# A change to a kernel

A Trainium2 kernel in raw Bass. Each change is traced through the code before it is run; then its result is given, and at the end why.

## The inputs

From the reference program:

~~~python
D_MODEL = 1024
BATCH = 1
SEQ = 512
DEPTH = 1
A_GROUPS = 4
A_GROUP_DIM = 128
A_WIDTH = A_GROUPS * A_GROUP_DIM
CHUNK = 128
N_HEADS = 4
HEAD_DIM = 128
B_WIDTH = N_HEADS * HEAD_DIM
KV_LATENT = 256
ROT_DIM = HEAD_DIM // 4
IDX_HEADS = 4
IDX_DIM = 64
IDX_ROT = IDX_DIM // 4
TOPK_MAX = 256
Q_BLOCK = 128
ROPE_THETA = 500000.0
N_BRANCHES = 2
PEER_HEADS = 8
PEER_KEY_DIM = 256
PEER_HALF = PEER_KEY_DIM // 2
N_KEYS = 128
N_EXPERTS = N_KEYS * N_KEYS
PEER_TOPK = 16
PEER_BLOCK = 128
EPS = 1e-6
SPLITS = (A_WIDTH, A_WIDTH, B_WIDTH, KV_LATENT, IDX_HEADS * IDX_DIM, IDX_DIM, IDX_HEADS, N_BRANCHES * D_MODEL)
IN_WIDTH = sum(SPLITS)
SPLIT_OFFSETS = tuple(int(o) for o in np.cumsum(SPLITS)[:-1])
D_MIX = D_MODEL
NEG = -1e30
FORCE = 1e6
F_FLOOR = 1e-30
NSA_HEADS = 8
NSA_KV_GROUPS = 2
NSA_HD = 64
CMP_LEN = 32
CMP_STRIDE = 16
CMP_HID = 256
SEL_BLOCK = 64
SEL_TOPK = 16
SEL_QBLOCK = 32
WINDOW = 512
WIN_QBLOCK = 128
HG_HEADS = 4
HG_DK = 128
HG_DV = 128
HG_CHUNK = 64
def setup_inputs(seed=0):
    out = dict(first_inputs(seed))
    for name, value in second_inputs(seed + 1).items():
        if name != "x":
            out[name + "_2"] = value
    return out
def setup_inputs(seed=0):
    import zlib
    import numpy as np
    out = dict(_drawn_inputs(seed))
    spreads = {}
    factors = {'norm1_g': 2.828,
     'v_norm_g': 7.087,
     'v_norm_b': 7.105,
     'kv_norm_g': 8.0,
     'q_norm_g': 8.0,
     'k_norm_g': 8.0,
     'norm2_g': 15.238,
     'ffn1_norm_2': 6.747,
     'mix_norm_2': 4.979,
     'cmp_pos_k_2': 200.0,
     'cmp_pos_v_2': 200.0,
     'hgrn_out_norm_2': 25.679,
     'ffn2_norm_2': 25.129,
     'final_norm_2': 21.615}
    for name, (base, spread) in spreads.items():
        noise = np.random.default_rng([zlib.crc32(name.encode()), seed]).standard_normal(out[name].shape)
        drawn = base * np.exp(spread * noise) if base else spread * noise
        out[name] = __import__('jax').numpy.asarray(drawn.astype(out[name].dtype))
    for name, factor in factors.items():
        out[name] = (out[name] * factor).astype(out[name].dtype)
    return out
~~~

## The kernel

This version passes the check below. Parts that the changes do not touch are left out, as marked.

~~~python
from contextlib import ExitStack
import concourse.bass as bass
from concourse import mybir
from concourse.alu_op_type import AluOpType as ALU
ACT = mybir.ActivationFunctionType
AX = mybir.AxisListType
F32 = mybir.dt.float32
F32R = mybir.dt.float32r
I32 = mybir.dt.int32
U32 = mybir.dt.uint32
P = 128
SEQ = 512
D = 1024
# ... lines 14 to 17 left out
RING = 4
SPARSE = 128
EXTRA = 16
# ... lines 21 to 23 left out
class Chip:
    def __init__(self, nc, ctx):
        self.nc, self.ctx = nc, ctx
    def sb(self, name, shape, dt=F32):
        return self.ctx.enter_context(self.nc.sbuf_tensor(name, shape, dt, align_bytes=256 if dt == F32R else 32))
    def ps(self, name, shape, dt=F32):
        return self.ctx.enter_context(self.nc.psum_tensor(name, shape, dt))
    def sem(self, name):
        return SEMAPHORES.take(self.nc, name)
class Semaphores:
    def __init__(self):
        self.managers, self.ended, self.zeroed = {}, [], []
    def take(self, nc, name):
        manager = nc.semaphore(name)
        taken = manager.__enter__()
# ... lines 39 to 59 left out
def three_products(pe, out, w_high, w_low, x_high, x_low, first, last, skip=False):
# ... lines 61 to 64 left out
class First:
# ... lines 66 to 70 left out
    def load(self, sp, w):
        sp.dma_start(self.raw[:], w).then_inc(self.landed, 16)
        self.loads += 1
# ... lines 74 to 76 left out
    def begin_low(self, dve):
        dve.wait_ge(self.begun, self.taken + 1)
        dve.tensor_tensor(self.low[:], self.raw[:, :BEGUN], self.high[:].bitcast(F32), ALU.subtract
                          ).then_inc(self.begun_low, 1)
class Gains:
# ... lines 82 to 85 left out
    def load(self, sp, d, names, which):
        for name in names:
            sp.dma_start(self.tile[:, self.names.index(name), :], d[name]).then_inc(self.landed[which], 16)
# ... lines 89 to 98 left out
    def high_part(self, act, kc):
        act.activation(self.hi[:, kc, :], self.hT[:, kc, :], ACT.Copy, scale=self.gain[:, kc:kc + 1]
                       ).then_inc(self.high, 1)
# ... lines 102 to 111 left out
class FirstPanel:
    def __init__(self, c, name, first, hi, lo, high, split, begun=True):
        self.first, self.turn, self.hi, self.lo, self.high, self.split = first, first.loads, hi, lo, high, split
        self.begun, self.size = begun, BEGUN if begun else PIECE
        if begun:
            first.taken += 1
            self.begun_turn, self.sems = first.taken, []
        else:
            self.high_begun, self.low_begun = self.sems = [c.sem(f"{name}_begun"), c.sem(f"{name}_begun_low")]
    def high_part(self, act):
        rest = slice(self.size, PANEL)
        act.wait_ge(self.first.landed, 16 * self.turn)
        if not self.begun:
            act.copy(self.hi[:, :self.size], self.first.raw[:, :self.size]).then_inc(self.high_begun, 1)
        act.copy(self.hi[:, rest], self.first.raw[:, rest]).then_inc(self.high, 1)
# ... lines 127 to 143 left out
    def parts(self, kc):
        cols = slice(kc * P, (kc + 1) * P)
# ... lines 146 to 195 left out
def ffn_stage(nc, first, name, hT, plain, up_w, down_w, norm_g, then_load=None, final=None, spare=None, then_plain=None):
# ... lines 197 to 200 left out
    H = D_FF % P
    LAST = n_hid - 1
    with ExitStack() as ctx:
# ... lines 204 to 216 left out
        HALF = SEQ // 2
# ... lines 218 to 248 left out
        def high_part(act, k):
            if k:
                act.wait_ge(landed[k % R], 16 * loads_of(k))
            if k >= R:
                act.wait_ge(used, k - R + 1)
            act.copy(hi[:, k % R, :], raw_of(k)).then_inc(high, 1)
# ... lines 255 to 264 left out
        with nc.Block(no_gpsimd_drain=then_plain is not None) as block:
# ... lines 266 to 325 left out
            def _(act):
# ... lines 327 to 336 left out
                for j in range(n_hid):
# ... lines 338 to 341 left out
                    rows = slice(0, H if j == LAST else P)
                    act.activation(scaled[rows, j % 2, 0, :], scaled[rows, j % 2, 0, :], ACT.Silu).then_inc(act_done, 1)
# ... lines 344 to 346 left out
                    act.copy(g_hi[rows, j, :], prod[rows, j % 2, :]).then_inc(hid_high, 1)
# ... lines 348 to 481 left out
            def _(pe):
                def up(k):
# ... lines 484 to 537 left out
                for k in range(2, n_up):
                    up(k)
# ... lines 540 to 564 left out
class PanelStream:
    def __init__(self, c, name, w, x_hi, x_lo, result, function, ring=None):
        self.w, self.x_hi, self.x_lo, self.result, self.n = w, x_hi, x_lo, result, w.shape[0]
        self.function = function
        if ring is None:
# ... lines 570 to 573 left out
            self.take_banks(c, name)
# ... lines 575 to 579 left out
        self.high, self.split, self.product, self.active = (
            c.sem(f"{name}_{x}") for x in ("high", "split", "product", "active"))
        self.sems = [*self.landed, *self.stored, self.high, self.split, self.product, self.active]
    def take_banks(self, c, name):
        self.ps = [c.ps(f"{name}_ps{s}", [P, SEQ]) for s in range(2)]
# ... lines 585 to 587 left out
    def load(self, sp, g, k, free=True):
        if free:
            sp.wait_ge(self.split, g * RING + k + 1)
        sp.dma_start(self.raw[k], self.w[bass.ds(g * RING + k, 1)].rearrange("o p f -> p (o f)")
                     ).then_inc(self.landed[k], 16)
    def store(self, sp, g, k):
        sp.wait_ge(self.active, g * RING + k + 1 + 2)
        sp.dma_start(self.result[bass.ds(g * RING + k, 1)].rearrange("o p f -> p (o f)"), self.out[:, k % 2, :]
                     ).then_inc(self.stored[k % 2], 16)
    def sync_groups(self, sp, start, end):
        with sp.Fori(start, end) as g:
            for k in range(RING):
                self.load(sp, g + 1, k)
                self.store(sp, g, k)
# ... lines 602 to 604 left out
    def sync(self, sp):
        self.start_store(sp)
        groups = self.n // RING
        for k in range(RING):
            self.load(sp, 0, k)
        self.sync_groups(sp, 0, groups - 1)
        for k in range(RING):
            self.store(sp, groups - 1, k)
# ... lines 613 to 621 left out
    def high_part(self, act, g, k):
        s = k % RING
        act.wait_ge(self.landed[s], g * 16 + 16 * (k // RING + 1))
        act.wait_ge(self.product, g * RING + (k + 1))
        act.copy(self.hi[:, s, :], self.raw[s]).then_inc(self.high, 1)
# ... lines 627 to 632 stand in the diff
        act.activation(self.out[:, s, :], self.ps[s][:], self.function).then_inc(self.active, 1)
    def low(self, eng, g, k):
        s = k % RING
        eng.wait_ge(self.high, g * RING + (k + 1))
# ... lines 637 to 649 left out
class Attention:
    TURNED, WEIGHED, STORED = 2, 3, 4
    def __init__(self, c, name, units, ident, banks=2, pairs=False):
        self.pairs = pairs
        self.units, self.ident, self.banks = units, ident, banks
        n = len(units)
# ... lines 656 to 670 left out
    def vector(self, dve, beside=None):
        n = len(self.units)
        for i in range(n + self.STORED):
            if i < n:
                u, w = self.units[i], self.units[i]["width"]
# ... lines 676 to 686 left out
            if i >= self.STORED:
                j = i - self.STORED
                dve.wait_ge(self.exped, j + 1)
                u, inverse = self.units[j], self.inverse[:, j:j + 1]
# ... lines 691 to 698 left out
                if u["add"]:
                    dve.wait_ge(self.stored, j)
                    done = dve.scalar_tensor_tensor(u["out"], result, inverse, u["out"], ALU.mult, ALU.add)
                else:
                    done = dve.tensor_scalar(u["out"], result, inverse, None, ALU.mult)
                done.then_inc(self.stored, 1)
    def scalar(self, act, beside=None):
        n = len(self.units)
        for i in range(n + self.TURNED):
            if i >= self.TURNED:
                j = i - self.TURNED
                w = self.units[j]["width"]
                act.wait_ge(self.turned, j + 1)
                if j >= 2:
                    act.wait_ge(self.weighted, j - 1)
                act.copy(self.probsT[:, j % 2, :w], self.t_ps[j % self.banks][:, :w]).then_inc(self.copied, 1)
            if i < n:
                w = self.units[i]["width"]
                act.wait_ge(self.shifted, i + 1)
                if i >= 2:
                    act.wait_ge(self.turned, i - 1)
                act.activation(self.probs[:, i % 2, :w], self.biased[:, i % 2, :w], ACT.Exp, scale=self.units[i]["scale"],
                               bias=self.shift[:, i:i + 1], accum_out=self.total[:, i:i + 1]
                               ).then_inc(self.exped, 1)
            if beside is not None:
                beside(i)
# ... lines 725 to 762 left out
def norm_and_project(nc, first, name, hT, x_hi, x_lo, gain, w, dst, plain, then_load=None, x_landed=None, ring=None,
# ... lines 764 to 766 left out
    with ExitStack() as ctx:
# ... lines 768 to 780 left out
        high, split, product, taken = named = [c.sem(f"{name}_{x}") for x in ("high", "split", "product", "taken")]
# ... lines 782 to 785 left out
        def high_part(act, k):
            if k:
                loads = k // R + min(k % R, 1) + (1 if halves and k == n - 1 else 0)
                act.wait_ge(landed[k % R], 16 * loads)
            if k >= R:
                act.wait_ge(product, k - R + 1)
            act.copy(hi[k % R], raw_of(k)).then_inc(high, 1)
# ... lines 793 to 796 left out
        with nc.Block() as block:
# ... lines 798 to 847 left out
            def _(dve):
# ... lines 849 to 863 left out
                for k in range(n):
                    dve.wait_ge(product, k + 1)
                    dve.tensor_tensor(dst[:, k, :], ps[k % BANKS][:], norm.rstd, ALU.mult
                                      ).then_inc(taken, 1)
# ... lines 868 to 878 left out
            def _(pe):
                for k in range(n):
                    if k:
                        pe.wait_ge(split, k + 1)
                    if k >= BANKS:
                        pe.wait_ge(taken, k - BANKS + 1)
# ... lines 885 to 897 left out
def project_onto(nc, first, name, x_hi, x_lo, w, hT, then_load, plain):
    n, R, BANKS = w.shape[0], RING, 4
    with ExitStack() as ctx:
# ... lines 901 to 906 left out
        high, split, product, taken = named = [c.sem(f"{name}_{x}") for x in ("high", "split", "product", "taken")]
# ... lines 908 to 910 left out
        with nc.Block() as block:
# ... lines 912 to 920 left out
            def _(act):
                def plain_high(k):
                    act.wait_ge(taken, k + 1)
# ... lines 924 to 937 left out
            def _(dve):
# ... lines 939 to 945 left out
                for k in range(n):
# ... lines 947 to 953 left out
                    dve.tensor_tensor(hT[:, k, :], hT[:, k, :], ps[k % BANKS][:], ALU.add).then_inc(taken, 1)
            @block.tensor
            def _(pe):
                for k in range(n):
                    if k:
                        pe.wait_ge(split, k + 1)
                    if k >= BANKS:
                        pe.wait_ge(taken, k - BANKS + 1)
# ... lines 962 to 973 left out
IDX_HEADS = 4
IDX_DIM = 64
TILES = SEQ // P
# ... lines 977 to 982 left out
class Smalls:
    def __init__(self, c):
        self.wsT = c.sb("m1_wsT", [P, A_GROUPS, P])
        self.bs = c.sb("m1_bs", [1, A_GROUPS, P])
# ... lines 987 to 996 left out
    def load(self, sp, d):
        sp.dma_start(self.posi[:], d["positions"].rearrange("a s -> (a s)").partition_broadcast(P)
                     ).then_inc(self.positions, 16)
        sp.dma_start(self.inv[:], d["inv"]).then_inc(self.positions, 16)
        sp.dma_start(self.rot[:], d["rot"]).then_inc(self.landed, 16)
        sp.dma_start(self.gains[:], d["gains"]).then_inc(self.landed, 16)
        sp.dma_start(self.wuk[:], d["wuk"]).then_inc(self.landed, 16)
        sp.dma_start(self.wuv[:], d["wuv"]).then_inc(self.landed, 16)
        sp.dma_start(self.wsT[:], d["wsT"]).then_inc(self.landed, 16)
        sp.dma_start(self.bs[:], d["bs"]).then_inc(self.landed, 16)
        sp.dma_start(self.vg[:], d["vg"].partition_broadcast(P)).then_inc(self.landed, 16)
        sp.dma_start(self.vb[:], d["vb"].partition_broadcast(P)).then_inc(self.landed, 16)
class Gates:
# ... lines 1010 to 1016 left out
        self.high, self.split, self.product, self.evicted = named = [c.sem(f"gs_{x}") for x in (
            "high", "split", "product", "evicted")]
# ... lines 1019 to 1021 left out
    def load(self, sp, k):
        if k == 0:
            self.first.load(sp, self.w[0])
            return
        if k >= 3:
            sp.wait_ge(self.split, k - 1)
        sp.dma_start(self.raw[:, k % 2, :], self.w[k]).then_inc(self.landed[k % 2], 16)
    def high_part(self, act, k):
        if k == 0:
            act.wait_ge(self.first.landed, 16 * self.turn)
        else:
            act.wait_ge(self.landed[k % 2], 16 * ((k + 1) // 2 if k % 2 else k // 2))
        if k >= 2:
            act.wait_ge(self.product, k - 1)
        act.copy(self.hi[:, k % 2, :], self.raw_of(k)).then_inc(self.high, 1)
# ... lines 1037 to 1045 left out
        cols = slice(kc * P, (kc + 1) * P)
        last = three_products(pe, ps[k % 2][:], self.hi[:, k % 2, cols], self.lo[:, k % 2, cols],
                              self.x_hi[:, kc, :], self.x_lo[:, kc, :], kc == 0, kc == KC - 1)
# ... lines 1049 to 1055 left out
    def store(self, sp, stored, k):
        sp.wait_ge(self.evicted, k + 1)
        sp.dma_start(self.result[k], self.out[:, k % 2, :]).then_inc(stored[k % 2], 16)
def prepare_and_select(nc, smalls, gs, gs_stored, proj, kT, vv, wi, ident, select, ya_hi, ya_lo):
    with ExitStack() as ctx:
        c = Chip(nc, ctx)
        ones = c.sb("m1_ones", [P, P])
        wsT, bs, vg, vb, gains = smalls.wsT, smalls.bs, smalls.vg, smalls.vb, smalls.gains
# ... lines 1064 to 1085 left out
        S = {x: c.sem(f"m1_{x}") for x in (
            "const", "twice", "masked", "gelu", "vt", "ln_var", "ln_sd", "vnorm", "seq", "sq", "job", "took", "ms", "root", "rstd",
            "half", "angle", "sines", "normed", "off", "centred", "gated", "low", "z", "relu", "added", "causal", "scored", "copied")}
        small, job, took, seq = smalls.landed, S["job"], S["took"], S["seq"]
        R128, R64 = 0, 1
        units = [(t, h) for t in range(1, TILES) for h in range(IDX_HEADS)]
# ... lines 1092 to 1102 left out
        with nc.Block() as block:
# ... lines 1104 to 1226 left out
            def _(dve):
                done, done_norms = [0], [0]
                def then(instruction):
                    done[0] += 1
                    instruction.then_inc(seq, 1)
                    dve.wait_ge(seq, done[0])
# ... lines 1233 to 1255 left out
                def rope(x, tile, kind, plain=None):
# ... lines 1257 to 1266 left out
                    dve.wait_ge(seq, done[0])
# ... lines 1268 to 1326 left out
                dve.wait_ge(seq, done[0])
# ... lines 1328 to 1396 left out
            def _(pe):
                at = [0]
                def parts(count):
# ... lines 1400 to 1537 left out
def attend_selected(nc, first, proj, kT, vv, select, ident, yb_hi, yb_lo, then_load):
    with ExitStack() as ctx:
# ... lines 1540 to 1551 left out
        LAST = TILES - 1
# ... lines 1553 to 1603 left out
def merge_and_project(nc, first, w_merge, gates, w_o, hT, then_load, ya_hi, ya_lo, yb_hi, yb_lo, m_hi, m_lo, plain):
    n_all, R, G, BANKS = 2 * KC, RING, 3, 4
    POOL_LOWS = KC + 2
    with ExitStack() as ctx:
# ... lines 1608 to 1617 left out
        S = {x: c.sem(f"mg_{x}") for x in ("high", "split0", "early_split", "pool_split", "late_split", "product", "gated", "a", "b",
                                           "merged", "m_high", "m_split", "taken")}
# ... lines 1620 to 1629 left out
        def low_part(eng, k, done):
            eng.wait_ge(S["high"], k + 1)
            eng.tensor_tensor(lo[:, k % R, :], raw_of(k), hi[:, k % R, :].bitcast(F32), ALU.subtract).then_inc(done, 1)
        with nc.Block() as block:
# ... lines 1634 to 1649 left out
            def _(act):
# ... lines 1651 to 1668 left out
                for f in range(KC):
# ... lines 1670 to 1673 left out
                    if 1 <= f <= plain.ahead:
                        act.wait_ge(S["taken"], f)
# ... lines 1676 to 1681 left out
            def _(dve):
# ... lines 1683 to 1700 left out
                for f in range(KC):
# ... lines 1702 to 1708 left out
                    dve.tensor_tensor(hT[:, f, :], hT[:, f, :], ps[f % BANKS][:], ALU.add).then_inc(S["taken"], 1)
            @block.tensor
            def _(pe):
                for n in range(KC):
# ... lines 1713 to 1716 left out
                    for out, y_hi, y_lo, at in ((pa[n % 2], ya_hi, ya_lo, 0), (pb[n % 2], yb_hi, yb_lo, 4)):
                        for i in range(4):
# ... lines 1719 to 1721 left out
                            w_hi, w_lo = panel0.parts(at + i) if n == 0 else (hi[:, n % R, cols], lo[:, n % R, cols])
# ... lines 1723 to 1725 left out
                for f in range(KC):
                    k = KC + f
                    wait_low(pe, k)
                    if f >= BANKS:
                        pe.wait_ge(S["taken"], f - BANKS + 1)
# ... lines 1731 to 1738 left out
def first_mixer(nc, first, gains, x_landed, hT, x_hi, x_lo, s_hi, s_lo, d, then_plain):
    with ExitStack() as ctx:
        ya_hi, ya_lo, yb_hi, yb_lo = s_hi[:, :4, :], s_lo[:, :4, :], s_hi[:, 4:, :], s_lo[:, 4:, :]
        with ExitStack() as inner:
            c = Chip(nc, inner)
# ... lines 1744 to 1752 left out
            with ExitStack() as preparing:
                gs = Gates(Chip(nc, preparing), first, d["w_gates"], x_hi, x_lo, gs_out, d["gates"])
                smalls = Smalls(Chip(nc, preparing))
                def load_smalls_and_gates(sp):
                    gs.load(sp, 0)
                    gs.load(sp, 1)
                    smalls.load(sp, d)
                    gains.load(sp, d, gains.names[1:], 1)
# ... lines 1761 to 1764 left out
            def wait_gates_and_load(sp):
                for s in range(2):
                    sp.wait_ge(gs_stored[s], 16 * gs.n // 2)
                first.load(sp, d["w_merge"][0])
            attend_selected(nc, first, proj, kT, vv, select, ident, yb_hi, yb_lo, wait_gates_and_load)
            SEMAPHORES.end_stage(gs_stored)
        m_hi, m_lo = (Chip(nc, ctx).sb(x, [P, KC, SEQ], F32R) for x in ("m_hi", "m_lo"))
        merge_and_project(nc, first, d["w_merge"], d["gates"], d["w_o"], hT,
                          lambda sp: first.load(sp, d["peer_wq"][0]), ya_hi, ya_lo, yb_hi, yb_lo, m_hi, m_lo, then_plain)
# ... lines 1774 to 1779 left out
def route_tokens(nc, stream, units, qT, keys, keys_landed, iota, packed, chosen, parted):
    with ExitStack() as ctx:
        c = Chip(nc, ctx)
# ... lines 1783 to 1792 left out
        half = c.sb("rt_half", [P, 2, PEER_HEADS, PEER_TOPK], U32)
        halff = c.sb("rt_halff", [P, 2, PEER_HEADS, PEER_TOPK])
        found = c.sb("rt_found", [P, PEER_HEADS, PEER_TOPK, PEER_TOPK])
        result = c.sb("rt_result", [P, 3, PEER_HEADS, PEER_TOPK])
        total = c.sb("rt_total", [P, PEER_HEADS])
# ... lines 1798 to 1806 stand in the diff
                                           "exped", "resulted", "turned", "stored", "listed")}
        with nc.Block() as block:
            @block.sync
# ... lines 1810 to 1816 stand in the diff
                stream.start_low(pool)
                pool.memset(ident[:], 0.0).then_inc(S["const"], 1)
                pool.wait_ge(S["const"], 1)
                pool.affine_select(out=ident[:], in_=ident[:], compare_op=ALU.not_equal, fill=1.0, base=0,
                                   pattern=[[-1, P]], channel_multiplier=1).then_inc(S["const"], 1)
# ... lines 1822 to 1825 left out
                for n in range(units + 2):
                    stream.low(pool, 0, n)
            @block.tensor
            def _(pe):
# ... lines 1830 to 1847 left out
                stream.start_tensor(pe)
                score(0)
                for t in range(TILES):
                    if t + 1 < TILES:
                        score(t + 1)
                    for n in range(share):
                        if t >= 1 and n == TURN_AT:
                            turn(t - 1)
                        if t == TILES - 1 and n == share - 1:
                            turn(t)
                        stream.tensor(pe, 0, t * share + n)
            @block.scalar
            def _(act):
# ... lines 1861 to 1871 left out
                stream.start_high(act)
                for t in range(TILES):
                    if t + 1 < TILES:
                        copy_scores(t + 1)
                    for n in range(share):
                        if t >= 1 and n == EXPS_AT:
                            exps(t - 1)
                        if t == 3 and n == TURN_AT:
                            act.wait_ge(S["listed"], 2)
                            each = SLOTS // PARTS
                            for part in range(PARTS):
                                act.dma_start(chosen[part * EXTRA:(part + 1) * EXTRA, :, SLOTS:],
# ... lines 1884 to 1890 stand in the diff
                def all_of(instructions):
                    for instruction in instructions:
                        done[0] += 1
                        instruction.then_inc(S["seq"], 1)
                    dve.wait_ge(S["seq"], done[0])
# ... lines 1896 to 1926 left out
                for t in range(TILES):
# ... lines 1928 to 1937 left out
                    if t == 2:
                        list_chosen(1, EXTRA, listed)
# ... lines 1940 to 1965 left out
def build_routing(nc, stream, done, iota, packed, routing, load_ahead, ahead):
    B, DEEP = 4, 3
    BLOCK = TOKENS
    per_block = BLOCK // B
# ... lines 1970 to 1977 stand in the diff
        c = Chip(nc, ctx)
        rows_hot = ahead.route[:, 1].rearrange("p b s -> p (b s)").rearrange("p (k b n) -> p k b n", k=DEEP, b=B)
        gate_parts = ahead.prod
        gate_high, gate_low = gate_parts[:, 0, :], gate_parts[:, 1, :]
# ... lines 1982 to 1989 stand in the diff
        hot_shape, both_shape = [P, B, N_KEYS], [P, B, 2, N_KEYS]
        with nc.Block() as block:
            @block.vector
            def _(dve):
                gates = packed[:, 2, SPARSE:]
                dve.tensor_copy(gate_high.bitcast(F32R), gates).then_inc(S["parts"], 1)
                dve.wait_ge(S["parts"], 1)
                dve.tensor_tensor(gate_low, gates, gate_high, ALU.subtract).then_inc(S["parts"], 1)
# ... lines 1998 to 2024 stand in the diff
                ahead.vector(dve, stream)
            @block.gpsimd
            def _(pool):
                for k in range(done + 2, stream.n):
                    stream.low(pool, 0, k)
            @block.tensor
# ... lines 2031 to 2040 stand in the diff
                                         cols_hot[:, k, b].rearrange("p h n -> p (h n)"), start=True, stop=True)
                    last.then_inc(S["product"], 1)
                for p in range(panels):
                    stream.tensor(pe, 0, done + p)
                    for n in steps_behind(p):
                        step(n)
            @block.scalar
# ... lines 2048 to 2075 stand in the diff
                    act.wait_ge(stored[o], 16 * (n_blocks // 2))
            @block.sync
# ... lines 2078 to 2083 stand in the diff
                load_ahead(sp)
                for k in range(RING):
                    stream.store(sp, groups - 1, k)
                ahead.wait_first(sp)
    SEMAPHORES.end_stage(S.values())
class Ahead:
# ... lines 2090 to 2101 left out
    def scalar(self, act, stream):
        act.wait_ge(stream.product, stream.n + 1)
        act.wait_ge(self.b_landed[0], 16)
        act.copy(stream.hi[:, 0, :], stream.raw[0]).then_inc(self.b0_high, 1)
        act.wait_ge(self.prod0_done, 1)
        act.copy(self.g_hi[:, 0, EXTRA:], self.prod[:, 0, EXTRA:]).then_inc(self.hid0_high, 1)
    def vector(self, dve, stream):
# ... lines 2109 to 2113 left out
        dve.tensor_tensor(stream.lo[:, 0, :], stream.raw[0], stream.hi[:, 0, :].bitcast(F32), ALU.subtract
                          ).then_inc(self.b0_split, 1)
        dve.wait_ge(self.hid0_high, 1)
        dve.tensor_tensor(self.g_lo[:, 0, EXTRA:], self.prod[:, 0, EXTRA:], self.g_hi[:, 0, EXTRA:].bitcast(F32), ALU.subtract
# ... lines 2118 to 2121 left out
def combine_experts(nc, first, stream, ahead, hT, hidden, routing, chosen, parted, table, gathered, down_w, then_load, then_plain):
    J = RING
    n_panels = hidden.shape[0]
    pairs_of = n_panels // (2 * J)
    with ExitStack() as ctx:
        c = Chip(nc, ctx)
        b_raw, b_hi, b_lo = stream.raw, stream.hi, stream.lo
        unit, route, prod, g_hi, g_lo = ahead.unit, ahead.route, ahead.prod, ahead.g_hi, ahead.g_lo
        V = len(gathered) - 2
        n_slots = chosen.shape[2]
        rows = c.sb("cb_rows", [P, V, D])
# ... lines 2133 to 2135 left out
        merge = c.sb("cb_merge", [P, SPARSE + EXTRA])
# ... lines 2137 to 2145 left out
        with nc.Block(no_gpsimd_drain=True) as block:
            @block.sync
            def _(sp):
# ... lines 2149 to 2159 left out
                stream.wait_stored(sp, stream.n)
# ... lines 2161 to 2169 left out
            def _(act):
                def body(p, n, i):
# ... lines 2172 to 2176 left out
                    act.copy(g_hi[:, j, EXTRA:], prod[:, i % 2, EXTRA:]).then_inc(hid_high, 1)
# ... lines 2178 to 2191 left out
            def _(dve):
# ... lines 2193 to 2211 left out
                def add_row(n):
# ... lines 2213 to 2215 left out
                    if n % SLOTS:
                        done = dve.scalar_tensor_tensor(total, rows[:, n % V, :], weight[:, n:n + 1], total,
                                                        ALU.mult, ALU.add)
                    else:
                        done = dve.tensor_scalar(total, rows[:, n % V, :], weight[:, n:n + 1], None, ALU.mult)
                    done.then_inc(row_added, 1)
# ... lines 2222 to 2241 left out
            def _(pool):
# ... lines 2243 to 2247 left out
                def row(n):
                    pool.indirect_dma_start(rows[:, n % V, :], None, table,
# ... lines 2250 to 2254 left out
                stream.wait_stored(pool, stream.n)
# ... lines 2256 to 2259 left out
                whole, parts = merge[:, :SPARSE], merge[:, SPARSE:]
                pool.affine_select(out=whole, in_=whole, compare_op=ALU.not_equal, fill=1.0, base=0,
                                   pattern=[[-1, SPARSE]], channel_multiplier=1).then_inc(merge_ready, 1)
                for part in range(PARTS):
                    pool.wait_ge(merge_ready, part + 2)
                    pool.affine_select(out=parts, in_=parts, compare_op=ALU.not_equal, fill=1.0,
                                       base=-part * EXTRA, pattern=[[-1, EXTRA]], channel_multiplier=1
# ... lines 2267 to 2280 left out
            def _(pe):
                pe.sem_inc(used, J)
                def products_of(f, j, first, last):
                    cols = slice(f * P, (f + 1) * P)
                    return three_products(pe, y_ps[f][:, SPARSE + EXTRA:], b_hi[:, j, cols], b_lo[:, j, cols],
                                          g_hi[:, j, EXTRA:], g_lo[:, j, EXTRA:], first, last, skip=True)
                def panel(n, i, first):
# ... lines 2288 to 2290 left out
                    for f in range(KC):
                        done = products_of(f, j, first, False)
                    done.then_inc(used, 1)
# ... lines 2294 to 2302 left out
                for f in range(KC):
                    for group, tokens in enumerate((slice(0, SPARSE), slice(SPARSE, SPARSE + EXTRA))):
# ... lines 2305 to 2308 left out
                for f in range(KC):
                    for j in (J - 2, J - 1):
                        done = products_of(f, j, False, j == J - 1)
                    done.then_inc(y_done, 1)
    SEMAPHORES.end_stage([*ahead.sems, *stream.sems, parted, *sparse, *named])
def experts(nc, first, gains, hT, x_hi, x_lo, s_hi, s_lo, d, routing, hidden, gathered, plain, then_plain):
    searching = EARLY_CHUNKS[0]
    with ExitStack() as ctx:
        c = Chip(nc, ctx)
        iota = c.sb("ex_iota", [P, N_KEYS])
        packed = c.sb("ex_packed", [P, 3, SEQ])
        chosen = c.sb("ex_chosen", [P, 3, SLOTS + EXTRA], U32)
# ... lines 2321 to 2324 left out
        stream = PanelStream(c, "up", d["peer_u"], x_hi, x_lo, hidden, ACT.Gelu_apprx_tanh, ring)
        with ExitStack() as inner:
            qT = Chip(nc, inner).sb("ex_qT", [P, HALVES, SEQ])
            keys = Chip(nc, inner).sb("ex_keys", [P, HALVES, N_KEYS])
            def load_keys_and_units(sp):
                sp.dma_start(keys[:], d["subkeys"]).then_inc(keys_landed, 16)
                for k in range(RING):
                    stream.load(sp, 0, k, free=False)
            with ExitStack() as projecting:
                own_ring = Ring(raws, *(Chip(nc, projecting).sb(x, [P, RING, PANEL], F32R) for x in ("pq_hi", "pq_lo")))
                norm_and_project(nc, first, "pq", hT, x_hi, x_lo, gains.of("norm2_g"), d["peer_wq"], qT, plain,
                                 load_keys_and_units, ring=own_ring)
            route_tokens(nc, stream, searching, qT, keys, keys_landed, iota, packed, chosen, parted)
        ahead = Ahead(c)
        rows = d["peer_v"].rearrange("(i j) f -> i j f", j=N_KEYS)
        def down(n):
            return rows[:, bass.ds(n, 1), :].rearrange("i o f -> i (o f)")
        def load_ahead(sp):
            for k in range(RING):
                sp.wait_ge(stream.split, stream.n + k + 1)
                sp.dma_start(ring.raw[k], down(k)).then_inc(ahead.b_landed[k], 16)
            sp.dma_start(ahead.route[:, 0], routing_of(routing, 0, RING)).then_inc(ahead.r_landed[0], 16)
            stream.wait_stored(sp, RING)
            for k in range(RING):
                sp.dma_start(ahead.unit[:, k, :], hidden[k, :, SPARSE:]).then_inc(ahead.h_landed[k], 16)
        build_routing(nc, stream, searching, iota, packed, routing, load_ahead, ahead)
        combine_experts(nc, first, stream, ahead, hT, hidden, routing, chosen, parted, d["peer_v"], gathered, down,
                        lambda sp: first.load(sp, d["gu1"][0]), then_plain)
NSA_HEADS = 8
NSA_GROUPS = 2
NSA_HD = 64
CMP_LEN = 32
CMP_STRIDE = 16
CMP_HID = 256
# ... lines 2359 to 2371 left out
def project_and_compress(nc, first, gain, hT, plain, d, proj, hg, f, qp, rstd, vsel, vwin, gates, o_tok, ident, far):
    scale = float(NSA_HD) ** -0.5
    NB = CMP_BLOCKS
    BOTH = NSA_GROUPS * NB
    SLOT, HALF = P // 4, P // 2
# ... lines 2377 to 2388 left out
    with ExitStack() as ctx:
        c = Chip(nc, ctx)
# ... lines 2391 to 2414 left out
        S = {x: c.sem(f"cp_{x}") for x in (
            "high", "split", "product", "taken",
# ... lines 2417 to 2436 left out
        with nc.Block() as block:
            @block.sync
            def _(sp):
                SEMAPHORES.zero(sp)
                def load(k):
                    if k >= R:
                        sp.wait_ge(S["split"], k - R + 1)
                    sp.dma_start(raw[:, k % R, :], weights_of(k)).then_inc(landed[k % R], 16)
# ... lines 2445 to 2492 left out
            def _(pe):
                def panel(k):
                    if k:
                        pe.wait_ge(S["split"], k + 1)
                    if k >= EARLY:
                        pe.wait_ge(S["taken"], (k - 3 if k >= EARLY + 3 else k - EARLY) + 1)
# ... lines 2499 to 2508 left out
                def turn(t):
                    if t == 0:
                        pe.wait_ge(S["const"], 4)
                        pe.wait_ge(S["taken"], 5)
# ... lines 2513 to 2518 left out
                def hidden_part(i):
                    pe.wait_ge(parts_landed[2 * i], 2 * 16)
                    pe.wait_ge(parts_landed[2 * i + 1], 2 * 16)
                    if i == 0:
                        pe.wait_ge(S["taken"], EARLY)
# ... lines 2524 to 2549 left out
                def score(t):
                    if t == 0:
                        pe.wait_ge(S["kcopied"], 1)
                        pe.wait_ge(S["copied"], TILES)
                        pe.wait_ge(S["taken"], 9)
# ... lines 2555 to 2597 left out
            def _(act):
                def high_part(k):
                    if k:
                        act.wait_ge(landed[k % R], 16 * (k // R + min(k % R, 1)))
                    if k >= R:
                        act.wait_ge(S["product"], k - R + 1)
                    act.copy(hi[:, k % R, :], raw_of(k)).then_inc(S["high"], 1)
# ... lines 2605 to 2612 left out
                def behind(k):
# ... lines 2614 to 2617 left out
                    if k in (13, 15):
                        e = PAIR[(k - 13) // 2]
                        act.wait_ge(S["taken"], n_nsa + e.stop)
                        act.activation(flat(f[:, e]), flat(z[:, e]), ACT.Sigmoid).then_inc(S["sig"], 1)
                        act.activation(flat(z[:, e]), flat(z[:, e]), ACT.Sigmoid, scale=-1.0).then_inc(S["nsig"], 1)
                    if k == GELU_AT:
                        act.wait_ge(S["part_used"], 2)
                        act.wait_ge(S["zeros"], 4)
                        for kv in range(2):
                            rows = slice(kv * HALF, kv * HALF + BOTH)
# ... lines 2628 to 2634 left out
                    if k in (17, n - 1):
                        e = PAIR[k - 17]
                        act.wait_ge(S["taken"], n_nsa + 4 + e.stop)
# ... lines 2638 to 2657 left out
            def _(dve):
                done = [0]
                def then(instruction):
                    done[0] += 1
                    instruction.then_inc(S["seq"], 1)
                    dve.wait_ge(S["seq"], done[0])
# ... lines 2664 to 2667 left out
                def take(k):
                    dve.wait_ge(S["product"], k + 1)
                    if NQ0 <= (NSA_ORDER[k] if k < n_nsa else -1) < NQ0 + 4:
                        r = NSA_ORDER[k] - NQ0
                        dve.scalar_tensor_tensor(place_of(k), bank(k)[:], qscale[:, r:r + 1], rstd[:], ALU.mult, ALU.mult
                                                 ).then_inc(S["taken"], 1)
                    else:
                        dve.tensor_tensor(place_of(k), bank(k)[:], rstd[:], ALU.mult).then_inc(S["taken"], 1)
                def fill_blocks(kv):
                    dve.wait_ge(S["taken"], kv + 1)
# ... lines 2678 to 2710 left out
                def store(t):
                    dve.wait_ge(S["out"], t + 1)
                    dve.tensor_copy(o_tok[:, t, :], o_ps[:]).then_inc(S["stored"], 1)
# ... lines 2714 to 2802 left out
def attend_and_recur(nc, first, att, c, w_hg, then_load, proj, hg, f, qp, rstd, ident, out_norm, o_tok, x_hi, x_lo):
# ... lines 2804 to 2824 left out
    S = {x: c.sem(f"hg_{x}") for x in (
        "high", "split0", "split", "product", "taken", "gate", "gain", "zeros", "masks", "v_turned", "v_copied", "paired", "same", "scored", "doubled", "keys_doubled", "masked",
        "k_turned", "k_copied", "added", "state", "whole", "squared", "mean", "root", "inverse", "normed",
        "y_turned", "y", "y_high", "y_low", "o_turned", "o_high", "o_low")}
# ... lines 2829 to 2856 left out
    with nc.Block() as block:
# ... lines 2858 to 2904 left out
        def _(pe):
            def panels_between(i):
                for n in range(steps_by(i), steps_by(i + 1)):
# ... lines 2908 to 2911 left out
                    elif kc == 0:
                        pe.wait_ge(S["split"], k)
                        pe.wait_ge(S["taken"], k)
# ... lines 2915 to 2918 left out
                if i == last_of[-1] + 1:
                    pe.wait_ge(S["taken"], N_LAST)
# ... lines 2921 to 2923 left out
            def turn_values(t):
                if t == 0:
                    pe.wait_ge(S["taken"], N_LAST // 2)
# ... lines 2927 to 3033 left out
        def _(act):
# ... lines 3035 to 3041 left out
            def high_part(k):
                act.wait_ge(landed[k % R], 16 * (k // R + min(k % R, 1)))
                if k >= R:
                    act.wait_ge(S["product"], k - R + 1)
                act.copy(hi[:, k % R, :], raw_of(k)).then_inc(S["high"], 1)
# ... lines 3047 to 3050 left out
            def beside(i):
# ... lines 3052 to 3063 left out
                if i == MEAN_AT:
                    act.wait_ge(S["taken"], N_LAST)
# ... lines 3066 to 3080 left out
        def _(dve):
            def take(k):
                dve.wait_ge(S["product"], k + 1)
                dve.tensor_tensor(hg[:, HG_LAST[k], :], panel_ps[:], rstd[:], ALU.mult).then_inc(S["taken"], 1)
# ... lines 3085 to 3209 left out
def build_program(nc, a, out):
    with ExitStack() as ctx:
# ... lines 3212 to 3216 left out
        hidden = nc.dram_tensor("hidden", [sum(EARLY_CHUNKS), P, SEQ], F32).ap()
# ... lines 3218 to 3336 left out
~~~

## The check

Each version is built for the chip and then run in the instruction-level simulator with its race detector on. The run must end, and the outputs must be finite and agree with the reference within bounds. A version can fail by a data race, a semaphore race, a deadlock, NaN or inf, wrong values, a read of memory that it has not written, or a refusal by the build. The simulator fills memory that was never written with NaN and refuses most reads of bytes that still belong to an earlier tile. The race detector takes semaphore waits and drains, with what follows from them, as order. Queue order serves between TensorE's matmuls and transposes, except in the row-tile case below; on another engine it does not order a compute instruction's write after an earlier compute instruction's read, whatever the distance. It also counts as data races, when nothing orders them, two engines on one PSUM bank and 32-partition quadrant, reads included; two matmuls from different row tiles of one tiling mode into one bank and quadrant; and two Pool instructions in which different Q7 cores both read or both write the same 16 partitions, the cores being counted from each operand's start partition. A wait on an engine's compute instruction covers its earlier compute instructions. Most reads of SBUF or PSUM bytes last written under another tensor's name are refused, padding included.

## Change 1, to the kernel above

~~~diff
--- before.py
+++ after.py
@@ -627,6 +627,8 @@
     def scalar(self, act, g, k, ends):
         if not ends or g * RING + k + 2 < self.n:
             self.high_part(act, g, k + 2)
+        self.activate(act, g, k)
+    def activate(self, act, g, k):
         s = k % 2
         act.wait_ge(self.product, g * RING + (k + 1 + RING))
         act.wait_ge(self.stored[s], g * (RING // 2 * 16) + 16 * (k // 2 + 1))
@@ -1798,9 +1800,9 @@
         token = c.sb("rt_token", [P, 2])
         places = c.sb("rt_places", [SPARSE, 2, SLOTS])
         listed = qT[:EXTRA, 0:3, 0:SLOTS].bitcast(U32)
+        stream.take_banks(c, "rs")
         banks = [c.ps(f"rt_bank{i}", [P, SEQ]) for i in range(4)]
         out_ps = c.ps("rt_out", [P, SEQ])
-        stream.take_banks(c, "rs")
         share = units // TILES
         EXPS_AT, TURN_AT = share // 4, share * 2 // 3
         S = {x: c.sem(f"rt_{x}") for x in ("const", "scored", "copied", "searched", "seq", "shifted",
@@ -1810,7 +1812,12 @@
             def _(sp):
                 SEMAPHORES.zero(sp)
                 stream.start_store(sp)
-                stream.sync_groups(sp, 0, units // RING)
+                last = units // RING - 1
+                stream.sync_groups(sp, 0, last)
+                for k in range(RING):
+                    stream.load(sp, last + 1, k)
+                    if k < RING - 1:
+                        stream.store(sp, last, k)
                 sp.wait_ge(parted, 16 * PARTS)
             @block.gpsimd
             def _(pool):
@@ -1884,7 +1891,10 @@
                                               listed[:, :, part * each:(part + 1) * each]).then_inc(parted, 16)
                         if t == TILES - 1 and n == share - 3:
                             exps(t)
-                        stream.scalar(act, 0, t * share + n, ends=t == TILES - 1)
+                        if t * share + n < units - 1:
+                            stream.scalar(act, 0, t * share + n, ends=t == TILES - 1)
+                        else:
+                            stream.high_part(act, 0, units + 1)
             @block.vector
             def _(dve):
                 done = [0]
@@ -1970,8 +1980,9 @@
     n_blocks = DENSE // BLOCK
     n_steps = n_blocks * per_block
     panels = stream.n - done
+    unused = EXTRA // B
     def steps_behind(p):
-        return range(min(n_steps, 3 * p // 2), min(n_steps, 3 * (p + 1) // 2))
+        return range(min(n_steps, unused + 3 * p // 2), min(n_steps, unused + 3 * (p + 1) // 2))
     def tokens_of(n):
         return slice(SPARSE + n * B, SPARSE + (n + 1) * B)
     with ExitStack() as ctx:
@@ -1982,8 +1993,8 @@
         equal = c.sb("br_equal", [P, 2, B, N_KEYS])
         cols_hot = c.sb("br_col", [P, DEEP, B, 2, N_KEYS], F32R)
         block_out = c.sb("br_out", [P, 2, N_KEYS, BLOCK])
+        stream.take_banks(c, "bs")
         banks = [c.ps(f"br_bank{i}", [P, B, 2, N_KEYS]) for i in range(DEEP)]
-        stream.take_banks(c, "bs")
         S = {x: c.sem(f"br_{x}") for x in ("parts", "distance", "rows", "equal", "cols", "product", "taken",
                                            "stored0", "stored1")}
         stored = [S["stored0"], S["stored1"]]
@@ -1998,27 +2009,28 @@
                 dve.wait_ge(S["parts"], 2)
                 def cols(n):
                     k = n % DEEP
-                    if n >= DEEP:
-                        dve.wait_ge(S["product"], n - DEEP + 1)
+                    if n - unused >= DEEP:
+                        dve.wait_ge(S["product"], n - unused - DEEP + 1)
                     at = slice(n * B, (n + 1) * B)
                     dve.tensor_tensor(equal[:, n % 2], iota[:].unsqueeze(1).broadcast_to(hot_shape),
                                       packed[:, 1, tokens_of(n)].unsqueeze(2).broadcast_to(hot_shape), ALU.is_equal
                                       ).then_inc(S["equal"], 1)
-                    dve.wait_ge(S["equal"], n + 1)
+                    dve.wait_ge(S["equal"], n - unused + 1)
                     dve.tensor_tensor(cols_hot[:, k], equal[:, n % 2].unsqueeze(2).broadcast_to(both_shape),
                                       gate_parts[:, :, at].rearrange("p h b -> p b h").unsqueeze(3
                                       ).broadcast_to(both_shape), ALU.mult).then_inc(S["cols"], 1)
                 def take(n):
                     o, step = n // per_block % 2, n % per_block
-                    dve.wait_ge(S["product"], n + 1)
+                    dve.wait_ge(S["product"], n - unused + 1)
                     if n >= 2 * per_block:
                         dve.wait_ge(stored[o], 16 * (n // per_block // 2))
                     bank = banks[n % DEEP]
                     dve.tensor_reduce(block_out[:, o, :, step * B:(step + 1) * B].rearrange("p n b -> p b n"),
                                       bank[:].rearrange("p b h n -> p b n h"), AX.X, ALU.add).then_inc(S["taken"], 1)
-                cols(0)
-                cols(1)
-                for n in range(n_steps):
+                dve.memset(block_out[:, 0, :, 0:EXTRA], 0.0).then_inc(S["parts"], 1)
+                cols(unused)
+                cols(unused + 1)
+                for n in range(unused, n_steps):
                     if n + 2 < n_steps:
                         cols(n + 2)
                     take(n)
@@ -2031,10 +2043,10 @@
             def _(pe):
                 def step(n):
                     k = n % DEEP
-                    pe.wait_ge(S["rows"], n + 1)
-                    pe.wait_ge(S["cols"], n + 1)
-                    if n >= DEEP:
-                        pe.wait_ge(S["taken"], n - DEEP + 1)
+                    pe.wait_ge(S["rows"], n - unused + 1)
+                    pe.wait_ge(S["cols"], n - unused + 1)
+                    if n - unused >= DEEP:
+                        pe.wait_ge(S["taken"], n - unused - DEEP + 1)
                     for b in range(B):
                         last = pe.matmul(banks[k][:, b].rearrange("p h n -> p (h n)"),
                                          rows_hot[:, k, b, :].bitcast(F32R),
@@ -2048,28 +2060,31 @@
             def _(act):
                 def rows(n):
                     k = n % DEEP
-                    if n >= DEEP:
-                        act.wait_ge(S["product"], n - DEEP + 1)
+                    if n - unused >= DEEP:
+                        act.wait_ge(S["product"], n - unused - DEEP + 1)
                     hot = rows_hot[:, k].bitcast(F32R)
                     for b in range(B):
                         token = SPARSE + n * B + b
                         last = act.activation(hot[:, b, :], iota[:], ACT.Abs, bias=packed[:, 0, token:token + 1],
                                               scale=-1.0)
                     last.then_inc(S["distance"], 1)
-                    act.wait_ge(S["distance"], n + 1)
+                    act.wait_ge(S["distance"], n - unused + 1)
                     act.activation(hot, rows_hot[:, k], ACT.Relu, bias=1.0, scale=-1.0).then_inc(S["rows"], 1)
                 def store(o):
-                    act.wait_ge(S["taken"], (o + 1) * per_block)
+                    if o == 0:
+                        act.wait_ge(S["parts"], 3)
+                    act.wait_ge(S["taken"], (o + 1) * per_block - unused)
                     act.dma_start(routing[o].rearrange("i j s -> i (j s)"),
                                   block_out[:, o % 2].rearrange("p j s -> p (j s)")).then_inc(stored[o % 2], 16)
                 to_store = 0
+                stream.activate(act, 0, done - 1)
                 for p in range(panels):
                     if p == panels - 1:
                         ahead.scalar(act, stream)
                     for n in steps_behind(p):
                         rows(n)
                     stream.scalar(act, 0, done + p, ends=True)
-                    while to_store < n_blocks and 3 * p // 2 >= (to_store + 1) * per_block + 1:
+                    while to_store < n_blocks and 3 * p // 2 + unused >= (to_store + 1) * per_block + 1:
                         store(to_store)
                         to_store += 1
                 for o in range(2):
@@ -2078,6 +2093,7 @@
             def _(sp):
                 SEMAPHORES.zero(sp)
                 groups = stream.n // RING
+                stream.store(sp, done // RING - 1, RING - 1)
                 stream.sync_groups(sp, done // RING, groups - 1)
                 for o in range(2):
                     sp.wait_ge(stored[o], 16 * (n_blocks // 2))
~~~

### Trace

1. Hunks, in order.
 - `PanelStream.scalar` is split; the activation half becomes `activate`.
 - `route_tokens`: `stream.take_banks(c, "rs")` now precedes `rt_bank*` and `rt_out` (PSUM order).
 - SP there: the last group loads four panels and stores three.
 - ACT there: the last `scalar` becomes `stream.high_part(act, 0, units + 1)`.
 - `build_routing`: `unused = EXTRA // B`, and `steps_behind` starts at it; `stream.take_banks(c, "bs")` precedes `br_bank*`.
 - DVE, PE and ACT: counts on `product`, `equal`, `rows`, `cols`, `taken` and `distance` shift by `unused`. A memset of `block_out[:, 0, :, 0:EXTRA]` increments `parts`.
 - ACT: `store(0)` waits `parts` 3, and `stream.activate(act, 0, done - 1)` precedes the panel loop.
 - SP: `stream.store(sp, done // RING - 1, RING - 1)` precedes `sync_groups`.

2. `scalar` split. For one panel the order remains `high_part(k + 2)`, then the wait on `product`, the wait on `stored[s]`, and the activation from `self.ps[s]` into `self.out[:, s, :]`. Ordinary calls issue the same instructions.

3. SP in `route_tokens`. Is a load or a store stranded? With U = `units`, `last = U // 4 - 1`. The loop handles g = 0 to last - 1. The tail loads panels U to U + 3, waiting `split` U + 1 to U + 4, which are the values the old final trip used. It stores U - 4, U - 3 and U - 2. The highest store wait is `active` last·4 + 2 + 1 + 2 = U + 1. Panel n's store waits n + 3, so that value belongs to panel U - 2, whose activation is still issued in this stage. Nothing here waits for panel U - 1's activation.

4. ACT in `route_tokens`. At t·share + n = U - 1 the old call did `high_part(U + 1)` (when it exists) and then activated panel U - 1. The new branch keeps only the high part, with `landed` and `product` waits unchanged. GpSimd still runs `stream.low(pool, 0, n)` through U + 1, so it gets its `high` increment. No deadlock is created.

5. Which panel is left unread? PE is unchanged: at t = 3, n = share - 1 it issues `stream.tensor(pe, 0, t * share + n)`, that is panel U - 1, inside `route_tokens`. At that time `self.ps` holds the tensors made by `take_banks(c, "rs")`: `c.ps(f"{name}_ps{s}", [P, SEQ])`, so `rs_ps0` and `rs_ps1`. U is a multiple of 4, so (U - 1) % 2 = 1 and the product lies in `rs_ps1`. The body of `stream.tensor` is left out, but `activate` shows which bank it must fill: `self.ps[s]`, s = k % 2.

6. Who reads it? `build_routing` receives `searching` as `done`, the same number that `route_tokens` received as `units`. It calls `stream.take_banks(c, "bs")`, which sets `self.ps` to fresh tensors `bs_ps0` and `bs_ps1`. Then ACT issues `stream.activate(act, 0, done - 1)`: s = 1, wait `product` done + RING, then `act.activation(self.out[:, s, :], self.ps[s][:], self.function)`. The operand is `bs_ps1`.

7. Is `bs_ps1` the same bytes? Both stages now take the stream's pair before their other printed PSUM tensors, and `route_tokens` has closed its ExitStack. The two pairs therefore plausibly share addresses, and the values would be right on silicon: the Trainium skill's PSUM page says that data and bits persist until overwritten. The check goes further. It refuses most reads of bytes last written under another tensor's name. The last writer of that bank was a matmul through `rs_ps1`, and the read goes through `bs_ps1`.

8. Can something write `bs_ps1` before that read? PE's first panel in this stage is `done`, with s = 0, into `bs_ps0`. Panel `done + 1` would write `bs_ps1`, but that would destroy the panel still owed to `activate`; its exact wait is in lines left out. The `br_bank*` tensors are separate allocations. No printed line writes panel done - 1 under the new name. If the addresses differed instead, the read would meet bytes never written for this tensor. Either layout leads to a refused read.

9. Does the semaphore side hold regardless? Panels through U - 1 bring `product` to U + RING, with the initial RING implied by `activate`'s wait, so the wait is met and the read is reached. The read is certain, not schedule-dependent.

10. The rest of `build_routing`. EXTRA = 16. B = 4 gives `unused` = 4. First trips: `cols(4)` uses k = 1 and waits `equal` 1; `cols(5)` uses k = 2 and waits 2. `take(4)` waits `product` 1. `cols(7)` has 7 - 4 = 3 = DEEP and waits `product` 1, the step that used k = 1. PE `step(7)` waits `taken` 1, from `take(4)`, which freed bank 1. For the last n, all counts stand at n - 3. Consistent.

11. `equal[:, n % 2]` is rewritten two steps later. Between them `dve.wait_ge(S["equal"], n - unused + 1)` for the intervening step covers the earlier multiply on that queue, so the write after read is ordered.

12. Memset: columns 0:16 of buffer 0 equal steps 0 to 3, exactly those skipped; `take(4)` starts at column 16. `store(0)` waits `parts` 3 and `taken` per_block - 4, the number of takes in block 0. The later block reusing o = 0 waits `stored[0]`, which follows that store. The `parts` increments are all DVE's, in order. The memset is an fp32 SBUF write, legal on VectorE.

13. `store` issue condition: the left side gains `unused`, matching `steps_behind`, so each store still follows issue of its block's rows.

14. SP: `store(done // 4 - 1, 3)` waits `active` done + 2, raised by the new `activate` on another queue that does not depend on SP first. No cycle appears there.

15. Weighing: counts, steps and stores close. The one fault is that panel done - 1 is written in `rs_ps1` and activated from `bs_ps1`. It lies at the start of ACT's work in `build_routing`, on every schedule. The forecast is a refused read of bytes that belong to an earlier tensor. Some doubt remains only over how the check names reused PSUM.

Verdict before the run: it reads memory that it has not written, or goes out of bounds (chance of passing: 13 in 100).

### Result

The version read memory that it had not written, or went out of bounds.

~~~text
RuntimeError: Attempt to read data for psum tensor bs_ps1 (id: 47) accessed memory that's potentially conflicting with
  - rs_ps1 (line 30, 
~~~

## Trying a fix

Steps 5 to 7 found this. The message's `bs_ps1` (id 47) is the operand of `stream.activate(act, 0, done - 1)`; `rs_ps1` holds that product. It is cut after "line 30,". One pair must serve both stages, freed before `combine_experts`.

~~~diff
--- before.py
+++ after.py
@@ -1801,5 +1801,4 @@
         places = c.sb("rt_places", [SPARSE, 2, SLOTS])
         listed = qT[:EXTRA, 0:3, 0:SLOTS].bitcast(U32)
-        stream.take_banks(c, "rs")
         banks = [c.ps(f"rt_bank{i}", [P, SEQ]) for i in range(4)]
         out_ps = c.ps("rt_out", [P, SEQ])
@@ -1994,5 +1993,4 @@
         cols_hot = c.sb("br_col", [P, DEEP, B, 2, N_KEYS], F32R)
         block_out = c.sb("br_out", [P, 2, N_KEYS, BLOCK])
-        stream.take_banks(c, "bs")
         banks = [c.ps(f"br_bank{i}", [P, B, 2, N_KEYS]) for i in range(DEEP)]
         S = {x: c.sem(f"br_{x}") for x in ("parts", "distance", "rows", "equal", "cols", "product", "taken",
@@ -2351,4 +2349,6 @@
                 norm_and_project(nc, first, "pq", hT, x_hi, x_lo, gains.of("norm2_g"), d["peer_wq"], qT, plain,
                                  load_keys_and_units, ring=own_ring)
+            banked = ctx.enter_context(ExitStack())
+            stream.take_banks(Chip(nc, banked), "rs")
             route_tokens(nc, stream, searching, qT, keys, keys_landed, iota, packed, chosen, parted)
         ahead = Ahead(c)
@@ -2365,4 +2365,5 @@
                 sp.dma_start(ahead.unit[:, k, :], hidden[k, :, SPARSE:]).then_inc(ahead.h_landed[k], 16)
         build_routing(nc, stream, searching, iota, packed, routing, load_ahead, ahead)
+        banked.close()
         combine_experts(nc, first, stream, ahead, hT, hidden, routing, chosen, parted, d["peer_v"], gathered, down,
                         lambda sp: first.load(sp, d["gu1"][0]), then_plain)
~~~

The matmul and the activation now name one tensor, `rs_ps1`. The pair opens after the projection closes its PSUM and is freed before `combine_experts`. `br_bank*` takes six banks beside the pair's two, eight in all, as before. The new risk is an allocator that demands one closing order across SBUF and PSUM, since `qT` closes while the pair lives. A later race that the refusal hid is also possible; the shifted counts close, so passing is likely. Chance of passing: 86 in 100.

The patched version passed the check.

The run confirms the shared live pair and the allocators' closing order; the patched version was not run on a chip. The patch meets the check's ownership rule by keeping one allocation live; it adds no wait and keeps the delayed activation. If the two pairs had equal addresses, as is likely, a chip would do the same with and without the patch, and only the check is quieted. "One pair must serve both stages" is too strong: PE's last `stream.tensor` could likely move into `build_routing` instead, giving up its early start. Freeing the pair before `combine_experts` rests on left-out allocations of `y_ps`.

## Why change 1 failed

The deciding rule is the check's: most reads of SBUF or PSUM bytes last written under another tensor's name are refused, this activation's among them. Before the change, `stream.scalar` activated the last panel inside `route_tokens`, from the pair its matmul had filled, so each stage could take its own pair.

On a chip names do not exist, and the PSUM page says that data persists. With exactly equal addresses the value would be right, so likely only the checker objects; the exact addresses are not printed.

The trace in hindsight. The forecast was right, by the right cause; steps 5 to 7 decided it. The result settles step 7's doubt whether the pairs overlap: the message reports a conflict between them. It also settles step 15's doubt about reused PSUM names.

Steps 5, 8 and 9 leaned on the left-out body of `stream.tensor`, and step 9 inferred the initial `product` value from the wait in `activate`; the message bears out that the read was reached. The recount of step 10 holds: `unused` is 16 / 4 = 4, and `cols(7)` waits for `product` 1. The patched version keeps those shifted counts and passes.

To carry over. When a consumer is moved past a stage boundary, check that the on-chip tensor it reads, in PSUM or SBUF, is still the same live allocation its producer wrote; in this check, a new tensor at the same place does not inherit the data.
